# A change to a kernel

A Trainium2 kernel in Tile. Each change is traced through the code before it is run; then its result is given, and at the end why.

## The inputs

From the reference program:

~~~python
D_MODEL = 1024
BATCH = 1
SEQ = 256
DEPTH = 2
HEAD_DIM = 64
ROPE_THETA = 10000.0
BLOCK = 128
LN_EPS = 1e-5
POOL_WINDOWS = (2, 4, 8, 16)
POOL_GROUP = 64
POOL_WIDTH = len(POOL_WINDOWS) * POOL_GROUP
SWA_WINDOW = 128
SWA_Q_HEADS = 12
SWA_KV_HEADS = 4
SWA_Q_DIM = SWA_Q_HEADS * HEAD_DIM
SWA_KV_DIM = SWA_KV_HEADS * HEAD_DIM
DIL_PAIRS = ((128, 1), (512, 4), (2048, 16))
DIL_Q_HEADS = 8
DIL_KV_HEADS = 2
DIL_Q_DIM = DIL_Q_HEADS * HEAD_DIM
DIL_KV_DIM = DIL_KV_HEADS * HEAD_DIM
DIL_GROUP_IN = DIL_Q_DIM + 2 * DIL_KV_DIM
CONV_WIDTH = 512
CONV_K = 3
D_FF = 2816
N_EXPERTS = 8
TOP_K = 2
D_FF_EXPERT = 3584
MOE_BLOCK = 256
ALPHA = (2 * DEPTH) ** 0.25
BETA = (8 * DEPTH) ** -0.25
N_EVEN = (DEPTH + 1) // 2
N_ODD = DEPTH // 2
EVEN_IN = POOL_WIDTH + SWA_Q_DIM + 2 * SWA_KV_DIM
EVEN_MIX = POOL_WIDTH + SWA_Q_DIM
C_IN = len(DIL_PAIRS) * DIL_GROUP_IN
ODD_IN = C_IN + 3 * CONV_WIDTH
ODD_MIX = DIL_Q_DIM + CONV_WIDTH
~~~

The reference program's inputs, by name, type and shape:

~~~text
x: float32 [1, 256, 1024]
positions: int32 [1, 256]
ln_w: float32 [2, 2, 1024]
ln_b: float32 [2, 2, 1024]
even_w_in: float32 [1, 1024, 1536]
pool_w: float32 [1, 4, 64, 64]
pool_scale: float32 [1, 256]
swa_sinks: float32 [1, 12]
even_w_out: float32 [1, 1024, 1024]
ffn_w_gate: float32 [1, 1024, 2816]
ffn_w_up: float32 [1, 1024, 2816]
ffn_w_down: float32 [1, 2816, 1024]
odd_w_in: float32 [1, 1024, 3840]
conv_w: float32 [1, 3, 512]
odd_w_out: float32 [1, 1024, 1024]
router_w: float32 [1, 1024, 8]
moe_w_gate: float32 [1, 8, 1024, 3584]
moe_w_up: float32 [1, 8, 1024, 3584]
moe_w_down: float32 [1, 8, 3584, 1024]
~~~

## The kernel

This version passes the check below. Parts that the changes do not touch are left out, as marked.

~~~python
from contextlib import ExitStack
import numpy as np
import concourse.bass as bass
import concourse.tile as tile
from concourse import mybir
from concourse._compat import with_exitstack
from concourse.bass import ds
F32 = mybir.dt.float32
F32R = mybir.dt.float32r
BF16 = mybir.dt.bfloat16
I32 = mybir.dt.int32
AF = mybir.ActivationFunctionType
OP = mybir.AluOpType
AX = mybir.AxisListType
PSUM = bass.MemoryType.PSUM
T, D, HD = 256, 1024, 64
KC = D // 128
ALPHA = float((2 * 2) ** 0.25)
LN_EPS = 1e-5
F_DENSE, F_MOE, NE = 2816, 3584, 8
NFC = F_DENSE // 128
NCH = F_MOE // 512
PIECE = 2048
EVEN_PIECES, FFN_PIECES, ODD_PIECES = 10, NFC + NFC // 2, 19
MOE_BASE = EVEN_PIECES + FFN_PIECES + ODD_PIECES
OUT_BASE = MOE_BASE - 4
PER_EXPERT = NCH * 6
NPIECES = MOE_BASE + NE * PER_EXPERT + 6
NEG = -1e30
DILS = (1, 4, 16)
RAW1, RAW2, RAW3, AHEAD, HALVED = 2, 3, 6, 3, MOE_BASE + 4
FILL = [-2, -1, 0, 2, 7, 9]
LIMIT, UFROM = 6, 1
KEEP, FINE = (15, 15, 5, 8), 10
C_ID, C_IOTA, C_INV, C_RANK, C_FOLD, C_END = 0, 128, 256, 288, 296, 304
B_ID, B_TRI, B_ONE, B_MASK = 0, 128, 256, 384
M_EVA, M_EVB, M_ODA, M_ODB, M_END = 0, 128, 384, 768, 1536
def f32_consts():
    c = np.zeros((128, C_END), np.float32)
    c[:, C_ID:C_IOTA] = np.eye(128)
    c[:, C_IOTA:C_INV] = np.arange(128)
    c[:, C_INV:C_RANK] = np.float32(10000.0) ** (-np.arange(32, dtype=np.float32) / np.float32(32))
    c[:, C_RANK:C_FOLD] = 8 - np.arange(8)
    c[:16, C_FOLD:C_END] = np.tile(np.eye(8), (2, 1))
    return c
def bf16_consts():
    i = np.arange(128)[:, None]
    j = np.arange(128)[None, :]
    c = np.zeros((128, B_MASK + M_END), np.float32)
    c[:, B_ID:B_TRI] = np.eye(128)
    c[:, B_TRI:B_ONE] = i < j
    c[:, B_ONE:B_MASK] = 1.0
    m = c[:, B_MASK:]
    m[:, M_EVA:M_EVB] = np.where(j <= i, 0, NEG)
    m[:, M_EVB:M_EVB + 128] = np.where(i + 128 - j <= 127, 0, NEG)
    m[:, M_EVB + 128:M_ODA] = np.where(j <= i, 0, NEG)
    for g, dil in enumerate(DILS):
        own = np.where((j <= i) & ((i - j) % dil == 0), 0, NEG)
        d = i + 128 - j
        m[:, M_ODA + g * 128:M_ODA + g * 128 + 128] = own
        m[:, M_ODB + g * 256:M_ODB + g * 256 + 128] = np.where((d % dil == 0) & (d // dil <= 128), 0, NEG)
        m[:, M_ODB + g * 256 + 128:M_ODB + g * 256 + 256] = own
    return c
def windows():
    c = np.zeros((128, 4, 384), np.float32)
    s = np.arange(128)[:, None]
    for g, w in enumerate((2, 4, 8, 16)):
        for lo, hi, s0, t0 in ((0, 256, 0, 0), (256, 384, 128, 128)):
            t = np.arange(hi - lo)[None, :] + t0
            lag = t - s - s0
            mean = np.float32(1) / np.minimum(t + 1, w).astype(np.float32)
            c[:, g, lo:hi] = np.where((lag >= 0) & (lag < w), mean, 0) - (lag == 0)
    return c
@with_exitstack
def trunk(ctx, tc, stream, x_tok, x_t, pos, ln_w, ln_b, pool_bd, pool_sc, sinks, conv_w, router, cf, cb, windows,
          out, taps={}):
    nc = tc.nc
    def tap(name, ap):
        if name in taps:
            nc.gpsimd.dma_start(taps[name], ap)
    consts = ctx.enter_context(tc.tile_pool(name="consts", bufs=1))
    small = ctx.enter_context(tc.tile_pool(name="small", bufs=2))
    big = ctx.enter_context(tc.tile_pool(name="big", bufs=1))
    wsp = ctx.enter_context(tc.tile_pool(name="wsp", bufs=AHEAD + 1))
    wlp = ctx.enter_context(tc.tile_pool(name="wlp", bufs=AHEAD))
    raw1 = ctx.enter_context(tc.tile_pool(name="raw1", bufs=RAW1))
    early = ctx.enter_context(ExitStack())
    ep = early.enter_context(tc.tile_pool(name="early", bufs=1))
    ps1 = ctx.enter_context(tc.tile_pool(name="ps1", bufs=4, space=PSUM))
    wide = ctx.enter_context(ExitStack())
    ps2 = None
    def open_wide(pair):
        nonlocal ps2
        wide.close()
        ps2 = wide.enter_context(tc.tile_pool(name="ps2", bufs=2 if pair else 4, space=PSUM))
    def bank():
        return ps1.tile([128, 512], F32, name="bank")
    def bank2():
        return ps2.tile([128, 1024], F32, name="bank2")
    def acc():
        return ps2.tile([128, 512], F32, name="acc")
    def acc2():
        return [acc(), acc()]
    def big_tile(tag, pool=big):
        return pool.tile([128, KC * T], F32R, name=tag)
    def tok(i):
        return slice(i * 128, (i + 1) * 128)
    def split(hi, lo, src):
        nc.scalar.copy(hi, src)
        nc.vector.tensor_sub(lo, src, hi.bitcast(F32))
    class Weights:
        def __init__(self):
            self.order = list(range(MOE_BASE + 4))
            for s in range(1, NE * NCH):
                self.order += [MOE_BASE + 6 * s + j for j in range(6)]
            self.order += [MOE_BASE + 6 * NE * NCH + j for j in (4, 5)]
            self.raw, self.split, self.owner = {}, {}, {}
            self.free = {(raw1, "raw"): RAW1}
            self.held = 0
            self.limit = LIMIT
            self.taken = self.used = 0
            self.at_hi = self.at_lo = (0, 0)
        def slot(self, dt=F32):
            pool = next(p for p in self.free if self.free[p])
            self.free[pool] -= 1
            return pool, pool[0].tile([128, PIECE], dt, name="raw", tag=pool[1])
        def load(self):
            k = len(self.owner)
            self.owner[k], self.raw[k] = self.slot()
            self.fetch(k, range(2))
        def fetch(self, k, parts, of=2):
            w = PIECE // of
            for q in parts:
                c = slice(q * w, (q + 1) * w)
                nc.sync.dma_start(self.raw[k][:, c], stream[self.order[k]][:, c])
        def top_up(self):
            while len(self.owner) < len(self.order) and sum(self.free.values()) > self.held:
                self.load()
        def lend(self, tag):
            self.free[big, tag] = 1
            self.top_up()
        def hold(self, n):
            self.held += n
            self.top_up()
        def borrow(self):
            self.held -= 1
            return self.slot(F32R)
        def give_back(self, pool):
            self.free[pool] += 1
            self.top_up()
        def units(self, k):
            if k == 0:
                return 4
            return 2 if k < HALVED or k >= len(self.order) - FINE else 1
        def cut(self, at):
            k, q = at
            w = PIECE // self.units(k)
            return slice(q * w, (q + 1) * w)
        def step(self, at):
            k, q = at
            return (k, q + 1) if q + 1 < self.units(k) else (k + 1, 0)
        def hi(self, ahead=AHEAD):
            k, q = self.at_hi
            if k not in self.raw or k - self.used > ahead or k >= self.limit:
                return False
            if q == 0:
                self.split[k] = [wsp.tile([128, PIECE], F32R, name="wh"), None]
            c = self.cut(self.at_hi)
            nc.scalar.copy(self.split[k][0][:, c], self.raw[k][:, c])
            self.at_hi = self.step(self.at_hi)
            return True
        def lo(self):
# ... lines 173 to 175 left out
            if q == 0:
                if k == MOE_BASE - 1:
                    wl = big_tile("xth")
                else:
                    wl = (ep if k < OUT_BASE and k % 4 == 3 else wlp).tile([128, PIECE], F32R, name="wl")
# ... lines 181 to 188 left out
            return True
        def pump(self, n=1, full=False):
            for _ in range(n):
                self.hi(AHEAD if full else AHEAD - 1)
                k = self.at_lo[0]
                if k - self.used < AHEAD - 1 if k >= MOE_BASE else self.step(self.at_lo) != self.at_hi:
                    self.lo()
        def take(self, n):
            while self.at_lo <= (self.taken, self.units(self.taken) - 1):
                if self.at_lo == self.at_hi:
                    assert self.hi()
                assert self.lo()
            wh, wl = self.split[self.taken]
            self.taken += 1
            if n is None:
                return wh, wl
            return (wh.rearrange("p (k n) -> p k n", n=n), wl.rearrange("p (k n) -> p k n", n=n))
        def drop(self, pump=1):
            self.split.pop(self.used)
            if self.used == MOE_BASE - 1:
                self.lend("xth")
            self.used += 1
            self.pump(pump * self.units(self.used))
    dummy = consts.tile([128, 1], F32, name="dummy")
    def warm(func, after):
        nc.scalar.activation(dummy, after[:, :1], func, bias=eps, scale=0.0)
    def mm3(o, ah, al, bh, bl, start, stop):
        nc.tensor.matmul(o, ah, bh, start=start, stop=False)
        nc.tensor.matmul(o, al, bh, start=False, stop=False)
        nc.tensor.matmul(o, ah, bl, start=False, stop=stop)
    def keep(n):
        b = bank()
        for _ in range(n):
            nc.tensor.matmul(b[:, :384], identb, cbf, start=True, stop=True)
    W = Weights()
    x = consts.tile([128, 2, D], F32, name="x")
    cst = consts.tile([128, C_END], F32, name="cst")
    cbf = consts.tile([128, B_MASK], BF16, name="cbf")
    masks = ep.tile([128, M_END], BF16, name="masks")
    identf = cst[:, C_ID:C_IOTA]
    identb = cbf[:, B_ID:B_TRI]
    posi = small.tile([128, 2], I32, name="posi")
    psc = small.tile([128, 2], F32, name="psc")
    pbd = ep.tile([128, 2, 128], F32, name="pbd")
    snk = ep.tile([128, 12], F32, name="snk")
    nsnk = ep.tile([128, 12], F32, name="nsnk")
    cw = ep.tile([128, 4, 3], F32, name="cw")
    rw = consts.tile([128, KC, NE], F32, name="rw")
    eps = consts.tile([128, 1], F32, name="eps")
    xth, xtl = [big_tile(t).rearrange("p (k t) -> p k t", t=T) for t in ("xth", "xtl")]
    mh, ml = [big_tile(t).rearrange("p (k t) -> p k t", t=T) for t in ("mh", "ml")]
    ones_row = consts.tile([1, 128], F32, name="ones_row")
    nc.vector.memset(eps, LN_EPS)
    nc.vector.memset(ones_row, 1.0)
    def rope(pool, src, i, heads, is_q):
        n = heads * HD
        t = 3 if is_q else 0
        s4 = src.rearrange("p (h a f) -> p h a f", a=2, f=32)
        r = pool.tile([128, 512], F32, name="rope_r", tag="p")
        w = pool.tile([128, 512], F32, name="rope_w", tag="pt")
        r4 = r[:, :n].rearrange("p (h a f) -> p h a f", a=2, f=32)
        w4 = w[:, :n].rearrange("p (h a f) -> p h a f", a=2, f=32)
        nc.vector.tensor_mul(r4, s4, tab[:, i, t, None, None, :].to_broadcast([128, heads, 2, 32]))
        for a in range(2):
            nc.vector.tensor_mul(w4[:, :, a], s4[:, :, 1 - a],
                                 tab[:, i, t + 2 - a, None, :].to_broadcast([128, heads, 32]))
        nc.vector.tensor_add(r[:, :n], r[:, :n], w[:, :n])
        return r[:, :n].rearrange("p (h d) -> p h d", d=HD)
    def split_q(pool, q, heads):
        qs = pool.tile([128, 8, 2, HD], F32R, name="qs")
        split(qs[:, :heads, 0], qs[:, :heads, 1], q)
        return qs
    def flip_q(qs, i, heads, qt, h0):
        for c in range(0, heads, 4):
            b = bank()
            for h in range(4):
                nc.tensor.transpose(b[:, h * 128:(h + 1) * 128],
                                    qs[:, c + h].rearrange("p a d -> p (a d)").bitcast(F32), identf)
            nc.scalar.copy(qt[:, h0 + c:h0 + c + 4, tok(i)], b.rearrange("p (h t) -> p h t", t=128))
    def split_k(pool, k, heads):
        ks = pool.tile([128, 2, heads, 2, HD], F32R, name="ks")
        kb = k[:, :, None, :].to_broadcast([128, heads, 2, HD])
        split(ks[:, 0, :heads], ks[:, 1, :heads], kb)
        return ks
    def flip_k(ks, i, heads, kth, ktl, h0):
        for s, dst in enumerate((kth, ktl)):
            b = bank()
            for h in range(heads):
                nc.tensor.transpose(b[:, h * 128:(h + 1) * 128],
                                    ks[:, s, h].rearrange("p a d -> p (a d)").bitcast(F32), identf)
            nc.scalar.copy(dst[:, h0:h0 + heads, tok(i)],
                           b[:, :heads * 128].rearrange("p (h t) -> p h t", t=128))
    def mix_scale(pool, o, rden, heads):
        os = pool.tile([128, heads * HD], F32, name="o_sb", bufs=1)
        for src, c, n in o:
            nc.vector.tensor_mul(os[:, c:c + n].rearrange("p (h d) -> p h d", d=HD),
                                 src.rearrange("p (h d) -> p h d", d=HD),
                                 rden[:, c // HD:(c + n) // HD, None].to_broadcast([128, n // HD, HD]))
        return os
    def mix_flip(os, i, heads):
        for c in range(0, heads // 2, 4):
            m = min(4, heads // 2 - c)
            b = bank()
            for k in range(m):
                nc.tensor.transpose(b[:, k * 128:(k + 1) * 128], os[:, (c + k) * 128:(c + k + 1) * 128], identf)
            split(mh[:, c:c + m, tok(i)], ml[:, c:c + m, tok(i)],
                  b[:, :m * 128].rearrange("p (k t) -> p k t", t=128))
    def load_ln(layer, which, wb=None):
        if wb is None:
            wb = ep.tile([128, 2, D], F32, name="ln_wb")
        for a, src in enumerate((ln_w, ln_b)):
            row = src[layer, which]
            nc.sync.dma_start(wb[:, a], bass.AP(tensor=row.tensor, offset=row.offset, ap=[[0, 128], [1, D]]))
        return wb
    class Norm:
        def __init__(self, i, wb):
            self.i, self.wb = i, wb
            self.st = small.tile([128, 2, 6], F32, name="ln_st")
        def add(self, h, o):
            z = x[:, self.i, h * 512:(h + 1) * 512]
            nc.vector.scalar_tensor_tensor(z, z, ALPHA, o, op0=OP.mult, op1=OP.add)
            self.stat(h)
        def stat(self, h):
            nc.vector.bn_stats(self.st[:, h], x[:, self.i, h * 512:(h + 1) * 512])
        def finish(self):
            self.mv = small.tile([128, 2], F32, name="ln_mv")
            nc.vector.bn_aggr(self.mv, self.st)
            self.rs = small.tile([128, 1], F32, name="ln_rs")
            nc.scalar.activation(self.rs, self.mv[:, 1:2], AF.Sqrt, bias=eps)
        def centre(self, m):
            z = x[:, self.i, m]
            nc.vector.scalar_tensor_tensor(z, z, self.mv[:, 0:1], self.wb[:, 0, m], op0=OP.subtract, op1=OP.mult)
        def invert(self):
            nc.vector.reciprocal(self.rs, self.rs)
        def scale(self, m):
            z = x[:, self.i, m]
            nc.vector.scalar_tensor_tensor(z, z, self.rs, self.wb[:, 1, m], op0=OP.mult, op1=OP.add)
        def chunk(self, c):
            m = slice(c * 128, c * 128 + 256)
            self.centre(m)
            if c == 0:
                self.invert()
            self.scale(m)
        def flip(self, c):
            b = bank()
            for k in range(2):
                nc.tensor.transpose(b[:, k * 128:(k + 1) * 128],
                                    x[:, self.i, (c + k) * 128:(c + k + 1) * 128], identf)
            src = b[:, :256].rearrange("p (k t) -> p k t", t=128)
            hi, lo = xth[:, c:c + 2, tok(self.i)], xtl[:, c:c + 2, tok(self.i)]
            nc.scalar.copy(hi, src)
            self.late = lambda: nc.vector.tensor_sub(lo, src, hi.bitcast(F32))
        def to_xt(self):
            self.finish()
            for c in range(0, KC, 2):
                self.chunk(c)
                if c:
                    self.late()
                yield
                self.flip(c)
            self.late()
            yield
    def advance(gen, n=1):
        for _ in range(n):
            if gen is not None:
                next(gen, None)
    def finish(gen):
        for _ in gen:
            pass
    def proj_tok(o, piece, i, k0):
        wh, wl = piece
        for k in range(wh.shape[1]):
            mm3(o, xth[:, k0 + k, tok(i)], xtl[:, k0 + k, tok(i)], wh[:, k], wl[:, k],
                k0 + k == 0, k0 + k == KC - 1)
    def proj_feat(p, spread=False):
        wh, wl = p
        b = [bank(), bank()] if spread else [bank()] * 2
        o = [b[c][:, c * T:(c + 1) * T] for c in range(2)]
        steps = [(c, k) for k in range(KC) for c in range(2)] if spread else \
                [(c, k) for c in range(2) for k in range(KC)]
        for c, k in steps:
            s = slice(c * 128, (c + 1) * 128)
            mm3(o[c], wh[:, k, s], wl[:, k, s], xth[:, k], xtl[:, k], k == 0, k == KC - 1)
        return o
# ... lines 373 to 375 left out
        def mm(o, q, i, ks=range(4)):
            wh, wl = pieces[q]
            for k in ks:
                kk = 4 * (q % 2) + k
                mm3(o[q // 2], mh[:, kk, tok(i)], ml[:, kk, tok(i)], wh[:, k], wl[:, k], kk == 0, kk == KC - 1)
# ... lines 381 to 389 left out
    def pipeline(units, stages, after, fill=None):
        n, d = len(units), len(stages)
        live = [None] * n
        for t in range(n + d - 1):
            for s, stage in enumerate(stages):
                u = t - s
                if 0 <= u < n:
                    live[u] = stage(units[u], live[u])
                    if s == 0 and fill is not None:
                        fill(u)
                    if s == d - 1:
                        after(u)
    with tc.tile_pool(name="tmpp", bufs=1, side="right") as tmpp:
        xraw = tmpp.tile([128, KC, T], F32, name="xraw")
        def load_x(c):
            nc.sync.dma_start(xraw[:, c:c + 2], x_t[:, c:c + 2])
        def split_x(c):
            split(xth[:, c:c + 2], xtl[:, c:c + 2], xraw[:, c:c + 2])
        spin = tmpp.tile([128, 512], BF16, name="spin")
        nc.vector.memset(spin, 0.0)
        b = bank()
        for _ in range(KEEP[3]):
            nc.tensor.matmul(b, spin[:, :128], spin, start=True, stop=True)
        for k in range(2):
            W.owner[k], W.raw[k] = W.slot()
        load_x(0)
        W.fetch(0, range(0, 2), 4)
# ... lines 417 to 419 left out
        W.fetch(1, range(0, 1))
        load_x(6)
        W.fetch(1, range(1, 2))
        nc.sync.dma_start(cst, cf)
        nc.sync.dma_start(posi, pos)
        nc.gpsimd.dma_start(cbf, cb[:, :B_MASK])
        nc.gpsimd.dma_start(masks, cb[:, B_MASK:])
        for c in range(0, KC, 2):
            split_x(c)
            for _ in range(2 if c < 4 else 1):
                W.hi()
                W.lo()
        tab = ep.tile([128, 2, 6, 32], F32, name="tab")
        posf = tmpp.tile([128, 2], F32, name="posf")
        nc.vector.tensor_copy(posf, posi)
        ang = tmpp.tile([128, 2, 32], F32, name="ang")
        for i in range(2):
            nc.vector.tensor_scalar(ang[:, i], cst[:, C_INV:C_RANK], posf[:, i:i + 1], None, op0=OP.mult)
        turn = tmpp.tile([128, 2, 32], F32, name="turn")
        nc.vector.tensor_scalar(turn, ang, float(np.float32(1 / (2 * np.pi))), None, op0=OP.mult)
        nc.vector.tensor_scalar(turn, turn, 12582912.0, None, op0=OP.add)
        nc.vector.tensor_scalar(turn, turn, -12582912.0, None, op0=OP.add)
        for part in (-6.28125, -0.0019350051879882812, -3.019916050561733e-07):
            nc.vector.scalar_tensor_tensor(ang, turn, part, ang, op0=OP.mult, op1=OP.add)
        nc.vector.tensor_scalar(ang, ang, 3.1415925, -3.1415925, op0=OP.min, op1=OP.max)
        nc.scalar.activation(tab[:, :, 1, :], ang, AF.Sin)
        nc.vector.tensor_scalar(turn, ang, -1.0, None, op0=OP.mult)
        nc.vector.tensor_tensor(ang, ang, turn, op=OP.max)
        nc.vector.tensor_scalar(ang, ang, -1.0, float(np.float32(np.pi / 2)), op0=OP.mult, op1=OP.add)
        nc.scalar.activation(tab[:, :, 0, :], ang, AF.Sin)
        warm(AF.Exp, tab[:, 0, 0])
        nc.vector.tensor_scalar(tab[:, :, 2, :], tab[:, :, 1, :], -1.0, None, op0=OP.mult)
        nc.vector.tensor_scalar(tab[:, :, 3:6, :], tab[:, :, 0:3, :], HD ** -0.5, None, op0=OP.mult)
        W.hi(), W.hi(), W.lo(), W.lo()
        open_wide(False)
        kvb = acc2()
        for j in range(2):
# ... lines 457 to 459 left out
            W.drop(0)
    nc.sync.dma_start(pbd, pool_bd)
    nc.sync.dma_start(psc, pool_sc)
    nc.sync.dma_start(snk, bass.AP(tensor=sinks.tensor, offset=sinks.offset, ap=[[0, 128], [1, 12]]))
    nc.sync.dma_start(cw, conv_w)
    nc.sync.dma_start(rw, router)
    nc.sync.dma_start(x, x_tok.rearrange("(i p) d -> p i d", p=128))
    with tc.tile_pool(name="ev1", bufs=1) as e1, tc.tile_pool(name="ev2", bufs=2) as e2:
        wb = load_ln(0, 0)
        win = e1.tile([128, 4, 384], F32, name="win")
        nc.sync.dma_start(win, windows)
        qt = e1.tile([128, 12, T], F32R, name="qt")
        kth = e1.tile([128, 4, T], F32R, name="kth")
        ktl = e1.tile([128, 4, T], F32R, name="ktl")
        v = e1.tile([128, 2, 4, HD], F32, name="v")
# ... lines 475 to 501 left out
        u_tok = e1.tile([128, 2, T], F32, name="u_tok")
        dif = e1.tile([128, 2 * T], F32, name="dif")
        pool_w = W.take(256)
        def ev_fill(u):
            if u < 2:
                flip_q(qs[u], u, 4, qt, 8)
                b = bank()
                proj_tok(b[:, :256], pool_w, u, 0)
                nc.scalar.copy(u_tok[:, u], b[:, :256])
                if u == 1:
                    W.drop(0)
        nc.vector.tensor_scalar(nsnk, snk, -1.0, None, op0=OP.mult)
        nms, dens = [[e2.tile([128, 12], F32, name=f"{nm}{i}", bufs=1) for i in range(2)] for nm in ("nm", "den")]
        outs, mixes = {}, {}
        def ev_scores(un, _):
# ... lines 517 to 531 left out
            p = e2.tile([128, 4, 256], F32, name="p", tag="p")
# ... lines 533 to 537 left out
        def ev_flip(un, p):
            i, hq = un
            pt = e2.tile([128, 8, 128], F32, name="pt", tag="pt")
            for c in range(i + 1):
                pb = bank()
                for j in range(4):
                    a, k = divmod(4 * c + j, i + 1)
                    nc.tensor.transpose(pb[:, j * 128:(j + 1) * 128], p[:, a, k * 128:(k + 1) * 128], identf)
                eng = nc.vector.tensor_copy if c == 0 else nc.scalar.copy
                eng(pt[:, 4 * c:4 * c + 4].rearrange("p c t -> p (c t)"), pb)
            return pt
        def ev_values(un, pt):
            i, hq = un
            if hq == 0:
                outs[i] = [bank(), bank()]
            for a in range(4):
                h = 4 * hq + a
                o = outs[i][h // 8][:, h % 8 * HD:h % 8 * HD + HD]
                for k in range(i + 1):
                    nc.tensor.matmul(o, pt[:, a * (i + 1) + k], v[:, k, h // 3], start=k == 0, stop=k == i)
        def ev_after(u):
            if u % 3 == 2:
                i = u // 3
                es = e2.tile([128, 12], F32, name="es")
# ... lines 562 to 577 left out
            if u == 4:
# ... lines 579 to 582 left out
                pm = e1.tile([128, 2, T], F32, name="pm")
# ... lines 584 to 630 left out
    with tc.tile_pool(name="ffn", bufs=3) as fp:
# ... lines 632 to 634 left out
        def down(f, p, i, h):
            hh, hl = hs[f]
            n = slice(h * 512, (h + 1) * 512)
            mm3(o[i][h], hh[:, tok(i)], hl[:, tok(i)], p[0][:, f % 2, n], p[1][:, f % 2, n],
                f == 0, f == NFC - 1)
        def glu(b, i):
            sg = fp.tile([128, 128], F32, name="sgt", bufs=4)
            nc.scalar.activation(sg, b[:, :128], AF.Silu)
            nc.vector.tensor_mul(sg, sg, b[:, 128:256])
            return sg
        def flip_glu(pair):
            b = bank()
            for i, sg in enumerate(pair):
                nc.tensor.transpose(b[:, tok(i)], sg, identf)
            hh = fp.tile([128, T], F32R, name="hh", bufs=9)
            hl = fp.tile([128, T], F32R, name="hl", bufs=9)
            split(hh, hl, b[:, :T])
            hs.append((hh, hl))
        def part(p, ks):
            return [t[:, ks] for t in p]
# ... lines 655 to 693 left out
        for f in range(2, NFC):
# ... lines 695 to 699 left out
            sg = fp.tile([128, T], F32, name="sg")
            nc.scalar.activation(sg, g[0], AF.Silu)
            nc.vector.tensor_mul(sg, sg, g[1])
            hh = fp.tile([128, T], F32R, name="hh", bufs=9)
            hl = fp.tile([128, T], F32R, name="hl", bufs=9)
# ... lines 705 to 714 left out
        last = [W.take(D) for _ in range(2)]
# ... lines 716 to 733 left out
    with tc.tile_pool(name="od1", bufs=1) as e1, tc.tile_pool(name="od2", bufs=2) as e2:
        qt = e1.tile([128, 3, 8, T], F32R, name="qt")
        kth = e1.tile([128, 6, T], F32R, name="kth")
        ktl = e1.tile([128, 6, T], F32R, name="ktl")
        v = e1.tile([128, 2, 6, HD], F32, name="v")
        open_wide(False)
        late = []
        def ropes(i, g, kvb, qb):
            c = i * 256
            nc.scalar.copy(v[:, i, 2 * g:2 * g + 2].rearrange("p h d -> p (h d)"), kvb[:, c + 128:c + 256])
            ks = split_k(e2, rope(e2, kvb[:, c:c + 128], i, 2, False), 2)
            late.append(lambda: flip_k(ks, i, 2, kth, ktl, 2 * g))
            qs = split_q(e2, rope(e2, qb[i], i, 8, True), 8)
            late.append(lambda: flip_q(qs, i, 8, qt[:, g], 0))
# ... lines 748 to 785 left out
        def od_fill(u):
# ... lines 787 to 790 left out
            for f in (2 * FILL.index(u), 2 * FILL.index(u) + 1):
                if f % 3 == 0:
                    conv[0] = e2.tile([128, 3, T], F32, name="cv", tag="qs")
                t = conv[0][:, f % 3]
                nc.scalar.copy(t, b[f % 2])
                if f % 3 == 2:
# ... lines 797 to 799 left out
                    y = e2.tile([128, T], F32, name="cvy", bufs=1)
# ... lines 801 to 815 left out
        nms, dens = [[e2.tile([128, 8], F32, name=f"{nm}{i}", bufs=1) for i in range(2)] for nm in ("nm", "den")]
        outs, mixes = {}, {}
        def od_scores(un, _):
# ... lines 819 to 831 left out
            p = e2.tile([128, 3, 256], F32, name="p", tag="p")
            nc.scalar.activation(p[:, :, :nk], s3, AF.Exp, bias=nm[:, h:h + 1], accum_out=dens[i][:, h:h + 1])
            return p
        def blocks(i):
            return [(g, k) for g in range(3) for k in range(i + 1)]
        def od_flip(un, p):
            i, h = un
            pt = e2.tile([128, 6, 128], F32, name="pt", tag="pt")
            for c in range(0, 3 * (i + 1), 3):
                pb = bank()
                for j, (g, k) in enumerate(blocks(i)[c:c + 3]):
                    nc.tensor.transpose(pb[:, j * 128:(j + 1) * 128], p[:, g, k * 128:(k + 1) * 128], identf)
                eng = nc.vector.tensor_copy if c == 0 else nc.scalar.copy
                eng(pt[:, c:c + 3].rearrange("p c t -> p (c t)"), pb[:, :384])
            return pt
        def od_values(un, pt):
            i, h = un
            if h == 0:
                outs[i] = bank()
            for j, (g, k) in enumerate(blocks(i)):
                nc.tensor.matmul(outs[i][:, h * HD:(h + 1) * HD], pt[:, j], v[:, k, 2 * g + h // 4],
                                 start=j == 0, stop=j == 3 * (i + 1) - 1)
        def od_after(u):
            if u % 8 == 7:
                i = u // 8
                nc.vector.reciprocal(dens[i], dens[i])
                mixes[i] = mix_scale(e2, [(outs[i], 0, 512)], dens[i], 8)
            if u == 8:
                mix_flip(mixes[0], 0, 8)
            W.pump()
# ... lines 862 to 866 left out
    raw2 = ctx.enter_context(tc.tile_pool(name="raw2", bufs=RAW2, side="right"))
    rt = ctx.enter_context(tc.tile_pool(name="rt", bufs=1, side="right"))
    ln2 = ctx.enter_context(ExitStack())
    lp = ln2.enter_context(tc.tile_pool(name="ln2", bufs=1, side="right"))
    wb = load_ln(1, 0, lp.tile([128, 2, D], F32, name="ln_wb"))
    early.close()
    raw3 = ctx.enter_context(tc.tile_pool(name="raw3", bufs=RAW3))
    W.free[raw2, "raw"], W.free[raw3, "raw"] = RAW2, RAW3
    W.hold(2)
    mm, na, nb, oa, ob = proj_out(wb, lambda: None)
    ctx.enter_context(tc.manual_schedule())
    held = [W.borrow() for _ in range(2)]
    xkh, xkl = [t.rearrange("p (i d) -> p i d", i=2) for _, t in held]
    lgp = bank()
    lg0 = lgp[:, :2 * NE].rearrange("p (i e) -> p i e", e=NE)
    def route(norm, c):
        i = norm.i
        b = bank()
        for k in range(2):
            nc.tensor.transpose(b[:, tok(k)], x[:, i, (c + k) * 128:(c + k + 1) * 128], identf)
        xt = lp.tile([128, 2, 128], F32, name="xt", bufs=3)
        nc.scalar.copy(xt.rearrange("p k t -> p (k t)"), b[:, :256])
        def logits():
            for k in range(2):
                nc.tensor.matmul(lg0[:, i], xt[:, k], rw[:, c + k], start=c + k == 0, stop=c + k == KC - 1)
        return logits
    def split_tokens(i):
        split(xkh[:, i], xkl[:, i], x[:, i])
# ... lines 895 to 941 left out
    for _ in range(4):
        W.hi()
    tap("x3", x)
    if "stop" in taps:
        return
    def small3(name, dt=F32):
        return rt.tile([128, 2, NE], dt, name=name)
    def bc(a):
        return a[:, :, None].to_broadcast([128, 2, NE])
    lg = small3("lg")
    rank = cst[:, None, C_RANK:C_FOLD].to_broadcast([128, 2, NE])
    tops, hots = [], []
    for r in range(2):
        src = lg0 if r == 0 else lg
        m = rt.tile([128, 2], F32, name=f"top{r}")
        nc.vector.tensor_reduce(m, src, axis=AX.X, op=OP.max)
        eq = small3(f"eq{r}")
        nc.vector.tensor_tensor(eq, src, bc(m), op=OP.is_equal)
        nc.vector.tensor_mul(eq, eq, rank)
        best = rt.tile([128, 2], F32, name=f"best{r}")
        nc.vector.tensor_reduce(best, eq, axis=AX.X, op=OP.max)
        hot = small3(f"hot{r}")
        nc.vector.tensor_tensor(hot, eq, bc(best), op=OP.is_equal)
        if r == 0:
            nc.vector.scalar_tensor_tensor(lg, hot, -3.0e38, lg0, op0=OP.mult, op1=OP.add)
        tops.append(m)
        hots.append(hot)
    sel = small3("sel", BF16)
    nc.vector.tensor_add(sel, hots[0], hots[1])
    psb = bank()
    tri, ones = cbf[:, B_TRI:B_ONE], cbf[:, B_ONE:B_MASK]
    nc.tensor.matmul(psb[:, 0:8], tri, sel[:, 0], start=True, stop=True)
    nc.tensor.matmul(psb[:, 8:16], ones, sel[:, 0], start=True, stop=False)
    nc.tensor.matmul(psb[:, 8:16], tri, sel[:, 1], start=False, stop=True)
    nc.tensor.matmul(psb[:, 16:24], ones, sel[:, 0], start=True, stop=False)
    nc.tensor.matmul(psb[:, 16:24], ones, sel[:, 1], start=False, stop=True)
    keep(KEEP[2])
    off = small3("off")
    nc.vector.tensor_scalar(off, sel, -1000.0, 1000.0, op0=OP.mult, op1=OP.add)
    gt = rt.tile([128, 2, 2], F32, name="gt")
    nc.vector.tensor_sub(gt[:, 1], tops[1], tops[0])
    nc.scalar.activation(gt[:, 1], gt[:, 1], AF.Exp)
    warm(AF.Silu, gt[:, 1])
    slot = small3("slot")
    nc.vector.tensor_add(slot, off, psb[:, :16].rearrange("p (i e) -> p i e", e=NE))
    iota = cst[:, C_IOTA:C_INV]
    class Gather:
        def __init__(self, pool, e0, n, base, tiles):
            self.n, w = n, n * 128
            self.w = w
            self.pool = pool
            self.oh = pool.tile([128, 2, n, 128], F32R, name="oh", bufs=1)
            for i in range(2):
                for e in range(n):
                    nc.vector.tensor_scalar(self.oh[:, i, e], iota, slot[:, i, ds(e0 + e, 1)], -float(base),
                                            op0=OP.subtract, op1=OP.is_equal)
            if tiles:
                self.xg = [t.rearrange("p (k s) -> p k s", s=w) for t in tiles]
            else:
                self.xg = [pool.tile([128, KC, w], F32R, name=f"xg{a}", bufs=1) for a in range(2)]
        def half(self, c, a, b, copy):
            w, per = self.w, 512 // self.w
            src = (xkh, xkl)[a]
            for k in range(per):
                for i in range(2):
                    nc.tensor.matmul(b[:, k * w:(k + 1) * w], src[:, i, (c + k) * 128:(c + k + 1) * 128],
                                     self.oh[:, i].rearrange("p e s -> p (e s)"), start=i == 0, stop=i == 1)
            copy(self.xg[a][:, c:c + per], b.rearrange("p (k s) -> p k s", s=w))
        def part(self, c):
            self.half(c, 0, bank(), nc.scalar.copy)
            self.half(c, 1, bank(), nc.vector.tensor_copy)
        def back(self):
            n = self.n
            b = bank()
            for e in range(n):
                for i in range(2):
                    c = e * 2 + i
                    nc.tensor.transpose(b[:, c * 128:(c + 1) * 128], self.oh[:, i, e].bitcast(F32), identf)
            self.oht = self.pool.tile([128, n, 2, 128], F32R, name="oht", bufs=1)
            nc.scalar.copy(self.oht, b[:, :n * 256].rearrange("p (e i t) -> p e i t", e=n, i=2))
    def half_proj(b, p, j, xh, xl):
        for k in range(4):
            kk = 4 * j + k
            mm3(b, xh[:, kk], xl[:, kk], p[0][:, k], p[1][:, k], kk == 0, kk == KC - 1)
    def flip_h(pool, h):
        b = bank()
        for k in range(4):
            nc.tensor.transpose(b[:, k * 128:(k + 1) * 128], h[:, k * 128:(k + 1) * 128], identf)
        hh = pool.tile([128, 4, 128], F32R, name="hh")
        hl = pool.tile([128, 4, 128], F32R, name="hl")
        split(hh, hl, b.rearrange("p (k t) -> p k t", t=128))
        return hh, hl
    def down_half(y, ht, j, n, p):
        if j == 0 or len(y) == 2:
            p = [t.rearrange("p (k n) -> p k n", n=512) if j == 0 else
                 t.rearrange("p (g k n) -> p k g n", g=2, n=256) for t in p]
            groups = [(y[j], p)]
        else:
            p = [t.rearrange("p (g k n) -> p g k n", g=2, n=256) for t in p]
            groups = [(y[1 + g][:, :256], [t[:, g] for t in p]) for g in range(2)]
        for o, (ph, pl) in groups:
            for c in range(4):
                mm3(o, ht[0][:, c], ht[1][:, c], ph[:, c], pl[:, c], n == 0 and c == 0, n == NCH - 1 and c == 3)
            yield
    def split_y(yh, yl, y):
        for h in range(2):
            m = slice(h * 512, (h + 1) * 512)
            split(yh[:, m], yl[:, m], y[h])
    def combine(ys, oht, gcol):
        yh, yl = ys
        for i in range(2):
            for h in range(2):
                m = slice(h * 512, (h + 1) * 512)
                b = bank()
                nc.tensor.matmul(b, oht[:, i], yh[:, m], start=True, stop=False)
                nc.tensor.matmul(b, oht[:, i], yl[:, m], start=False, stop=True)
                nc.vector.scalar_tensor_tensor(x[:, i, m], b, gcol(i), x[:, i, m], op0=OP.mult, op1=OP.add)
    ln2.close()
    moe = ctx.enter_context(ExitStack())
    m2 = moe.enter_context(tc.tile_pool(name="mo2", bufs=2, side="right"))
    ga = Gather(m2, 0, 2, 0, [big_tile(t) for t in ("mh", "ml")])
# ... lines 1063 to 1069 left out
    most = rt.tile([128, 1], F32, name="most")
    nc.vector.tensor_reduce(most, psb[:, 16:24], axis=AX.X, op=OP.max)
    mosti = rt.tile([128, 1], I32, name="mosti")
# ... lines 1073 to 1075 left out
    def gates():
        nc.vector.tensor_scalar(gt[:, 0], gt[:, 1], 1.0, None, op0=OP.add)
        nc.vector.reciprocal(gt[:, 0], gt[:, 0])
        nc.vector.tensor_mul(gt[:, 1], gt[:, 1], gt[:, 0])
        nc.vector.tensor_mul(gate, hots[0], bc(gt[:, 0]))
        nc.vector.tensor_mul(hots[1], hots[1], bc(gt[:, 1]))
        nc.vector.tensor_add(gate, gate, hots[1])
        nc.scalar.activation(x, x, AF.Copy, scale=ALPHA)
    def spread(a, h):
        m = slice(h * 512, (h + 1) * 512)
        b = bank()
        nc.tensor.matmul(b, ones_row, rows[:, a, m], start=True, stop=True)
        nc.scalar.copy(wb[:, a, m], b)
# ... lines 1089 to 1091 left out
    for e, n in [(e, n) for e in range(NE) for n in range(NCH)]:
        xh, xl = [t[:, :, tok(e % 2)] for t in gathers[e // 2].xg]
        gu = []
        for a in range(2):
# ... lines 1096 to 1100 left out
            if a == 0:
                h = m2.tile([128, 512], F32, name="h", bufs=1)
# ... lines 1103 to 1128 left out
        if prev is not None:
            finish(down_half(y, pht, 1, pn, W.take(None)))
            W.drop()
            if pn == NCH - 1:
                yb = W.borrow()
                yh, yl = yb[1][:, :D], yb[1][:, D:]
                split_y(yh, yl, y)
                todo = ((yh, yl), gathers[pe // 2].oht[:, pe % 2], lambda i, pe=pe: gate[:, i, pe:pe + 1])
        prev = (e, n, ht)
        if (e, n) == (NE - 2, 0):
            rows = big_tile("mh").bitcast(F32)[:1].rearrange("p (a d) -> p a d", a=2)
            for a, src in enumerate((ln_w, ln_b)):
                nc.sync.dma_start(rows[:, a], src[1, 1][None, :])
            wb = big_tile("ml").bitcast(F32).rearrange("p (a d) -> p a d", a=2)
        if (e, n) == (5, NCH - 1):
            for pool, _ in held:
                W.give_back(pool)
        if e % 4 == 1 and n == 1:
            W.hold(2)
        if n == 3:
            W.hold(1)
        if e and e % 4 == 0 and n == 0:
            for pool, _ in lent:
                W.give_back(pool)
    st = rt.tile([128, 2, 4, 6], F32, name="st")
    yb = W.borrow()
    yh, yl = yb[1][:, :D], yb[1][:, D:]
    e, n, ht = prev
    oht = gathers[e // 2].oht[:, e % 2]
    def stats(c, w):
        for q in range(c // 256, (c + w) // 256):
            for i in range(2):
                nc.vector.bn_stats(st[:, i, q], x[:, i, q * 256:(q + 1) * 256])
    def merge(c, w):
        m = slice(c, c + w)
        for i in range(2):
            b = bank()
            nc.tensor.matmul(b[:, :w], oht[:, i], yh[:, m], start=True, stop=False)
            nc.tensor.matmul(b[:, :w], oht[:, i], yl[:, m], start=False, stop=True)
            nc.vector.scalar_tensor_tensor(x[:, i, m], b[:, :w], gate[:, i, e:e + 1], x[:, i, m],
                                           op0=OP.mult, op1=OP.add)
        stats(c, w)
# ... lines 1171 to 1173 left out
    last = down_half(y, ht, 1, n, W.take(None))
    parts = [slice(512, 768), slice(768, D)]
    next(last)
    merge(0, 512)
    split(yh[:, parts[0]], yl[:, parts[0]], y[1][:, :256])
    next(last)
    split(yh[:, parts[1]], yl[:, parts[1]], y[2][:, :256])
    warm(AF.Sqrt, ht[0][:, 0].bitcast(F32))
# ... lines 1182 to 1184 left out
    moe.close()
    with tc.If(nmost > 128), tc.tile_pool(name="ov", bufs=1) as ov:
        with tc.For_i(0, NE, 1) as e:
            ga = Gather(ov, e, 1, 128, None)
            for c in range(0, KC, 4):
                ga.part(c)
            ga.back()
            y = acc2()
            def get(w, at):
                raw = raw2.tile([128, PIECE], F32, name="raw", tag="raw")
                wh = wsp.tile([128, PIECE], F32R, name="wh")
                wl = wlp.tile([128, PIECE], F32R, name="wl")
                nc.sync.dma_start(raw, stream[ds(e * PER_EXPERT + at, 1)])
                split(wh, wl, raw)
                return [t.rearrange("p (k n) -> p k n", n=w) if w else t for t in (wh, wl)]
            for n in range(NCH):
                at = MOE_BASE + 6 * n
                b = [bank(), bank()]
                for j in range(4):
                    half_proj(b[j // 2], get(512, at + j), j % 2, ga.xg[0], ga.xg[1])
                h = ov.tile([128, 512], F32, name="h")
# ... lines 1206 to 1210 left out
            yb = raw1.tile([128, PIECE], F32R, name="raw", tag="raw")
# ... lines 1212 to 1217 left out
        norm.st = st[:, norm.i]
# ... lines 1219 to 1229 left out
def pack(w, n):
    k, c = w.shape
    per = PIECE // n
    v = w.reshape(k // (128 * per), per, 128, c // n, n)
    return v.transpose(3, 0, 2, 1, 4).reshape(-1, 128, PIECE)
# ... lines 1235 to 1237 left out
    at = 0
    def put(v):
        nonlocal at
        s[at:at + len(v)] = v
        at += len(v)
# ... lines 1243 to 1301 left out
def kernel(**inputs):
# ... lines 1303 to 1307 left out
    args = [nc.dram_tensor(k, a.shape, mybir.dt.from_np(a.dtype), kind="ExternalInput").ap()
            for k, a in arrays.items()]
    o = nc.dram_tensor("out_0_dram", (1, T, D), F32, kind="ExternalOutput").ap()
# ... lines 1311 to 1315 left out
~~~

## The check

Each version is built for the chip and then run in the instruction-level simulator with its race detector on. The run must end, and the outputs must be finite and agree with the reference within bounds. A version can fail by a data race, a semaphore race, a deadlock, NaN or inf, wrong values, a read of memory that it has not written, or a refusal by the build. The simulator fills memory that was never written with NaN and refuses most reads of bytes that still belong to an earlier tile. Tile gives a tile its slot at its first write; tiles of one tag take their slots in the order in which the code first writes them, while other ready work may be reordered; a deadlock over slots is found when the kernel is built.

## Change 1, to the kernel above

~~~diff
--- before.py
+++ after.py
@@ -28,20 +28,18 @@
 NPIECES = MOE_BASE + NE * PER_EXPERT + 6
 NEG = -1e30
 DILS = (1, 4, 16)
-RAW1, RAW2, RAW3, AHEAD, HALVED = 2, 3, 6, 3, MOE_BASE + 4
+RAW1, RAW2, RAW3, AHEAD, HALVED = 2, 3, 7, 3, MOE_BASE + 4
 FILL = [-2, -1, 0, 2, 7, 9]
 LIMIT, UFROM = 6, 1
 KEEP, FINE = (15, 15, 5, 8), 10
-C_ID, C_IOTA, C_INV, C_RANK, C_FOLD, C_END = 0, 128, 256, 288, 296, 304
-B_ID, B_TRI, B_ONE, B_MASK = 0, 128, 256, 384
+C_ID, C_RANK, C_INV, C_END = 0, 128, 136, 168
+B_ID, B_TRI, B_ONE, B_IOTA, B_MASK = 0, 128, 256, 384, 512
 M_EVA, M_EVB, M_ODA, M_ODB, M_END = 0, 128, 384, 768, 1536
 def f32_consts():
     c = np.zeros((128, C_END), np.float32)
-    c[:, C_ID:C_IOTA] = np.eye(128)
-    c[:, C_IOTA:C_INV] = np.arange(128)
-    c[:, C_INV:C_RANK] = np.float32(10000.0) ** (-np.arange(32, dtype=np.float32) / np.float32(32))
-    c[:, C_RANK:C_FOLD] = 8 - np.arange(8)
-    c[:16, C_FOLD:C_END] = np.tile(np.eye(8), (2, 1))
+    c[:, C_ID:C_RANK] = np.eye(128)
+    c[:, C_INV:C_END] = np.float32(10000.0) ** (-np.arange(32, dtype=np.float32) / np.float32(32))
+    c[:, C_RANK:C_INV] = 8 - np.arange(8)
     return c
 def bf16_consts():
     i = np.arange(128)[:, None]
@@ -49,7 +47,8 @@
     c = np.zeros((128, B_MASK + M_END), np.float32)
     c[:, B_ID:B_TRI] = np.eye(128)
     c[:, B_TRI:B_ONE] = i < j
-    c[:, B_ONE:B_MASK] = 1.0
+    c[:, B_ONE:B_IOTA] = 1.0
+    c[:, B_IOTA:B_MASK] = np.arange(128)
     m = c[:, B_MASK:]
     m[:, M_EVA:M_EVB] = np.where(j <= i, 0, NEG)
     m[:, M_EVB:M_EVB + 128] = np.where(i + 128 - j <= 127, 0, NEG)
@@ -120,8 +119,8 @@
             self.limit = LIMIT
             self.taken = self.used = 0
             self.at_hi = self.at_lo = (0, 0)
-        def slot(self, dt=F32):
-            pool = next(p for p in self.free if self.free[p])
+        def slot(self, dt=F32, last=False):
+            pool = [p for p in self.free if self.free[p]][-1 if last else 0]
             self.free[pool] -= 1
             return pool, pool[0].tile([128, PIECE], dt, name="raw", tag=pool[1])
         def load(self):
@@ -144,7 +143,7 @@
             self.top_up()
         def borrow(self):
             self.held -= 1
-            return self.slot(F32R)
+            return self.slot(F32R, True)
         def give_back(self, pool):
             self.free[pool] += 1
             self.top_up()
@@ -222,10 +221,11 @@
             nc.tensor.matmul(b[:, :384], identb, cbf, start=True, stop=True)
     W = Weights()
     x = consts.tile([128, 2, D], F32, name="x")
-    cst = consts.tile([128, C_END], F32, name="cst")
-    cbf = consts.tile([128, B_MASK], BF16, name="cbf")
+    cst = consts.tile([128, C_INV], F32, name="cst")
+    iota = consts.tile([128, B_MASK - B_IOTA], BF16, name="iota")
+    cbf = ep.tile([128, B_IOTA], BF16, name="cbf")
     masks = ep.tile([128, M_END], BF16, name="masks")
-    identf = cst[:, C_ID:C_IOTA]
+    identf = cst[:, C_ID:C_RANK]
     identb = cbf[:, B_ID:B_TRI]
     posi = small.tile([128, 2], I32, name="posi")
     psc = small.tile([128, 2], F32, name="psc")
@@ -233,13 +233,10 @@
     snk = ep.tile([128, 12], F32, name="snk")
     nsnk = ep.tile([128, 12], F32, name="nsnk")
     cw = ep.tile([128, 4, 3], F32, name="cw")
-    rw = consts.tile([128, KC, NE], F32, name="rw")
     eps = consts.tile([128, 1], F32, name="eps")
     xth, xtl = [big_tile(t).rearrange("p (k t) -> p k t", t=T) for t in ("xth", "xtl")]
     mh, ml = [big_tile(t).rearrange("p (k t) -> p k t", t=T) for t in ("mh", "ml")]
-    ones_row = consts.tile([1, 128], F32, name="ones_row")
     nc.vector.memset(eps, LN_EPS)
-    nc.vector.memset(ones_row, 1.0)
     def rope(pool, src, i, heads, is_q):
         n = heads * HD
         t = 3 if is_q else 0
@@ -420,10 +417,13 @@
         W.fetch(1, range(0, 1))
         load_x(6)
         W.fetch(1, range(1, 2))
-        nc.sync.dma_start(cst, cf)
+        nc.sync.dma_start(cst, cf[:, :C_INV])
+        inv = tmpp.tile([128, C_END - C_INV], F32, name="inv")
+        nc.sync.dma_start(inv, cf[:, C_INV:])
         nc.sync.dma_start(posi, pos)
-        nc.gpsimd.dma_start(cbf, cb[:, :B_MASK])
+        nc.gpsimd.dma_start(cbf, cb[:, :B_IOTA])
         nc.gpsimd.dma_start(masks, cb[:, B_MASK:])
+        nc.gpsimd.dma_start(iota, cb[:, B_IOTA:B_MASK])
         for c in range(0, KC, 2):
             split_x(c)
             for _ in range(2 if c < 4 else 1):
@@ -434,7 +434,7 @@
         nc.vector.tensor_copy(posf, posi)
         ang = tmpp.tile([128, 2, 32], F32, name="ang")
         for i in range(2):
-            nc.vector.tensor_scalar(ang[:, i], cst[:, C_INV:C_RANK], posf[:, i:i + 1], None, op0=OP.mult)
+            nc.vector.tensor_scalar(ang[:, i], inv, posf[:, i:i + 1], None, op0=OP.mult)
         turn = tmpp.tile([128, 2, 32], F32, name="turn")
         nc.vector.tensor_scalar(turn, ang, float(np.float32(1 / (2 * np.pi))), None, op0=OP.mult)
         nc.vector.tensor_scalar(turn, turn, 12582912.0, None, op0=OP.add)
@@ -462,7 +462,6 @@
     nc.sync.dma_start(psc, pool_sc)
     nc.sync.dma_start(snk, bass.AP(tensor=sinks.tensor, offset=sinks.offset, ap=[[0, 128], [1, 12]]))
     nc.sync.dma_start(cw, conv_w)
-    nc.sync.dma_start(rw, router)
     nc.sync.dma_start(x, x_tok.rearrange("(i p) d -> p i d", p=128))
     with tc.tile_pool(name="ev1", bufs=1) as e1, tc.tile_pool(name="ev2", bufs=2) as e2:
         wb = load_ln(0, 0)
@@ -869,6 +868,11 @@
     ln2 = ctx.enter_context(ExitStack())
     lp = ln2.enter_context(tc.tile_pool(name="ln2", bufs=1, side="right"))
     wb = load_ln(1, 0, lp.tile([128, 2, D], F32, name="ln_wb"))
+    rw = lp.tile([128, KC, NE], F32, name="rw")
+    nc.sync.dma_start(rw, router)
+    cbf = lp.tile([128, B_IOTA], BF16, name="cbf")
+    nc.gpsimd.dma_start(cbf, cb[:, :B_IOTA])
+    identb = cbf[:, B_ID:B_TRI]
     early.close()
     raw3 = ctx.enter_context(tc.tile_pool(name="raw3", bufs=RAW3))
     W.free[raw2, "raw"], W.free[raw3, "raw"] = RAW2, RAW3
@@ -944,21 +948,21 @@
     tap("x3", x)
     if "stop" in taps:
         return
-    def small3(name, dt=F32):
-        return rt.tile([128, 2, NE], dt, name=name)
+    def small3(name, dt=F32, pool=rt):
+        return pool.tile([128, 2, NE], dt, name=name)
     def bc(a):
         return a[:, :, None].to_broadcast([128, 2, NE])
-    lg = small3("lg")
-    rank = cst[:, None, C_RANK:C_FOLD].to_broadcast([128, 2, NE])
+    lg = small3("lg", pool=lp)
+    rank = cst[:, None, C_RANK:C_INV].to_broadcast([128, 2, NE])
     tops, hots = [], []
     for r in range(2):
         src = lg0 if r == 0 else lg
         m = rt.tile([128, 2], F32, name=f"top{r}")
         nc.vector.tensor_reduce(m, src, axis=AX.X, op=OP.max)
-        eq = small3(f"eq{r}")
+        eq = small3(f"eq{r}", pool=lp)
         nc.vector.tensor_tensor(eq, src, bc(m), op=OP.is_equal)
         nc.vector.tensor_mul(eq, eq, rank)
-        best = rt.tile([128, 2], F32, name=f"best{r}")
+        best = lp.tile([128, 2], F32, name=f"best{r}")
         nc.vector.tensor_reduce(best, eq, axis=AX.X, op=OP.max)
         hot = small3(f"hot{r}")
         nc.vector.tensor_tensor(hot, eq, bc(best), op=OP.is_equal)
@@ -966,17 +970,17 @@
             nc.vector.scalar_tensor_tensor(lg, hot, -3.0e38, lg0, op0=OP.mult, op1=OP.add)
         tops.append(m)
         hots.append(hot)
-    sel = small3("sel", BF16)
+    sel = small3("sel", BF16, lp)
     nc.vector.tensor_add(sel, hots[0], hots[1])
     psb = bank()
-    tri, ones = cbf[:, B_TRI:B_ONE], cbf[:, B_ONE:B_MASK]
+    tri, ones = cbf[:, B_TRI:B_ONE], cbf[:, B_ONE:B_IOTA]
     nc.tensor.matmul(psb[:, 0:8], tri, sel[:, 0], start=True, stop=True)
     nc.tensor.matmul(psb[:, 8:16], ones, sel[:, 0], start=True, stop=False)
     nc.tensor.matmul(psb[:, 8:16], tri, sel[:, 1], start=False, stop=True)
     nc.tensor.matmul(psb[:, 16:24], ones, sel[:, 0], start=True, stop=False)
     nc.tensor.matmul(psb[:, 16:24], ones, sel[:, 1], start=False, stop=True)
     keep(KEEP[2])
-    off = small3("off")
+    off = small3("off", pool=lp)
     nc.vector.tensor_scalar(off, sel, -1000.0, 1000.0, op0=OP.mult, op1=OP.add)
     gt = rt.tile([128, 2, 2], F32, name="gt")
     nc.vector.tensor_sub(gt[:, 1], tops[1], tops[0])
@@ -984,7 +988,6 @@
     warm(AF.Silu, gt[:, 1])
     slot = small3("slot")
     nc.vector.tensor_add(slot, off, psb[:, :16].rearrange("p (i e) -> p i e", e=NE))
-    iota = cst[:, C_IOTA:C_INV]
     class Gather:
         def __init__(self, pool, e0, n, base, tiles):
             self.n, w = n, n * 128
@@ -995,10 +998,7 @@
                 for e in range(n):
                     nc.vector.tensor_scalar(self.oh[:, i, e], iota, slot[:, i, ds(e0 + e, 1)], -float(base),
                                             op0=OP.subtract, op1=OP.is_equal)
-            if tiles:
-                self.xg = [t.rearrange("p (k s) -> p k s", s=w) for t in tiles]
-            else:
-                self.xg = [pool.tile([128, KC, w], F32R, name=f"xg{a}", bufs=1) for a in range(2)]
+            self.xg = [t.rearrange("p (k s) -> p k s", s=w) for t in tiles]
         def half(self, c, a, b, copy):
             w, per = self.w, 512 // self.w
             src = (xkh, xkl)[a]
@@ -1136,13 +1136,15 @@
                 todo = ((yh, yl), gathers[pe // 2].oht[:, pe % 2], lambda i, pe=pe: gate[:, i, pe:pe + 1])
         prev = (e, n, ht)
         if (e, n) == (NE - 2, 0):
+            aux = W.borrow()[1].bitcast(F32)
+            ones_row = aux[:1, :128]
+            nc.vector.memset(ones_row, 1.0)
             rows = big_tile("mh").bitcast(F32)[:1].rearrange("p (a d) -> p a d", a=2)
             for a, src in enumerate((ln_w, ln_b)):
                 nc.sync.dma_start(rows[:, a], src[1, 1][None, :])
             wb = big_tile("ml").bitcast(F32).rearrange("p (a d) -> p a d", a=2)
-        if (e, n) == (5, NCH - 1):
-            for pool, _ in held:
-                W.give_back(pool)
+        if (e, n) == (NE - 3, 4):
+            W.hold(1)
         if e % 4 == 1 and n == 1:
             W.hold(2)
         if n == 3:
@@ -1150,7 +1152,7 @@
         if e and e % 4 == 0 and n == 0:
             for pool, _ in lent:
                 W.give_back(pool)
-    st = rt.tile([128, 2, 4, 6], F32, name="st")
+    st = aux[:, 256:304].rearrange("p (i q s) -> p i q s", i=2, q=4)
     yb = W.borrow()
     yh, yl = yb[1][:, :D], yb[1][:, D:]
     e, n, ht = prev
@@ -1185,7 +1187,8 @@
     moe.close()
     with tc.If(nmost > 128), tc.tile_pool(name="ov", bufs=1) as ov:
         with tc.For_i(0, NE, 1) as e:
-            ga = Gather(ov, e, 1, 128, None)
+            xb = raw1.tile([128, PIECE], F32R, name="raw", tag="raw")
+            ga = Gather(ov, e, 1, 128, [xb[:, :KC * 128], xb[:, KC * 128:]])
             for c in range(0, KC, 4):
                 ga.part(c)
             ga.back()
~~~

### Trace

1. The hunks, in order.
- Constants: `RAW3` goes from 6 to 7; `C_ID, C_RANK, C_INV, C_END` = 0, 128, 136, 168; `B_IOTA` = 384, `B_MASK` = 512.
- `f32_consts`, `bf16_consts`: iota moves to `cb[:, 384:512]`; the fold columns go.
- `slot(last)`, `borrow`: borrowed tiles come from the last pool with a free slot.
- Tiles: `cst` is [128,136]; new bf16 `iota` in `consts`; `cbf` [128,384] in `ep`; `rw` and `ones_row` leave `consts`.
- Prologue: new `inv` in `tmpp`; split loads of `cf` and `cb`; `ang` reads `inv`.
- Early `rw` load removed.
- After `load_ln(1, 0)`: `rw` and a second `cbf` in `lp`; `identb` rebound.
- Router temporaries `lg`, `eq`, `best`, `sel`, `off` move to `lp`.
- `Gather` always takes `tiles`.
- Expert loop: `aux` borrowed at (6,0) with `ones_row`; `give_back` of `held` at (5,6) removed; `hold(1)` at (5,4).
- `st` becomes `aux[:, 256:304]`.
- Overflow branch: `xb` from `raw1`, tag "raw".

2. Constant layout. `cst` takes `cf[:, :136]`: identity in 0:128, rank in 128:136 (8 values). `inv` takes `cf[:, 136:168]`, 32 columns, the width of `ang[:, i]`. `cbf` takes `cb[:, :384]`, `iota` takes `cb[:, 384:512]`, and `masks` takes `cb[:, 512:]`, 1536 columns. All three `cb` loads are on GpSimd, which the Trainium skill, "DMA: Bandwidth & Descriptors", names as the queue that can cast. In `keep`, `b[:, :384]` still matches a 384-wide `cbf`.

3. Is bf16 `iota` exact and legal? Integers 0..127 need 7 bits, and bf16 holds 8 significant bits. The instruction is `tensor_scalar(oh, iota, slot, -base)` on VectorE, with an SBUF stream, an fp32 pointer scalar and an immediate. The ALU works in fp32, so `iota - slot == -base` gives the same one-hots as before.

4. Which `cbf` does `keep` see? It is a closure over `trunk`'s variables, so calls after the rebinding use the `lp` copy, and the rebinding precedes `early.close()`. The printed readers `tri`, `ones` and `keep(KEEP[2])` come before `ln2.close()`. So do `route` (`rw`) and `slot = off + psb`, the last printed readers of `off` and `sel`. Lines 1063 onward are partly left out; a use of `cbf`, `identb`, `rw` or `sel` there cannot be seen.

5. Slot accounting. `free` has keys in this order: raw1 (2), `(big,"xtl")` (lent), `(big,"xth")` (lent), raw2 (3), raw3 (7).
- Holds: 2 before `held`; 2 at (1,1) and (5,1); 1 at each n == 3; the new 1 at (5,4).
- The hold at (5,3) served the borrow made at trip (6,0) for `pe` = 5. The new hold at (5,4) serves `aux` in the same trip.
- The hold at (7,3) serves the final `yb`.
- `top_up` loads only while free exceeds `held`, so a held slot is reserved once raw pieces drain.

Removing the give-back keeps two slots out for good. That leaves the stream one slot richer until (5,6) and two poorer afterwards, counting `aux`. Of 14 slots, `xkh`, `xkl`, `aux`, `yb` and two `lent` take six, and eight remain for an `AHEAD` of 3.

6. Does the overflow branch find its slots? Inside the `If`, `xb` and `yb` use raw1 (2 slots) and `get` uses raw2 (3 slots). `xkh` and `xkl` are read there by `Gather.half`. `aux` is read after it through `norm.st = st[:, norm.i]`. These three are live across the branch.
- At `W.hold(2)` raw3 has just gained 7 free slots. `top_up` takes from the first pool with room, so it fills raw1, raw2 and then raw3, down to 2 free.
- Both remaining slots are in raw3, and `borrow` takes the last pool, so `xkh` and `xkl` sit in raw3.
- `xb` is last read in `half_proj`. `yb` is written after the n loop, so one trip needs at most two raw1 slots.

7. Where does `aux` sit? At (6,0) loads prefer the first free pool, so the slots left free by holds drift to the last pools, and `borrow` takes the last. That places `aux` in raw3 or raw2. No cycle follows in the branch with `aux` in raw3.

8. Shapes of `xb`. With n = 1, w = 128 and `KC * 128` = 1024, each half rearranges to [128, 8, 128], the former `xg` shape. `part(0)` and `part(4)` write `xg[a][:, 0:4]` and `[:, 4:8]` for both a, so all 2048 columns are written before `half_proj` reads them.

9. Contents of `aux`.
- `ones_row` is partition 0, columns 0:128, set by the memset at (6,0).
- `spread` also reads `rows` and `wb`, first bound in that same block, so its calls come later, and it picks up the new name.
- As `lhsT`, `ones_row` is an fp32 [1,128] view at partition 0, matching fp32 `rows`.
- `st` is columns 256:304 = 2·4·6 = 48 elements, disjoint from `ones_row`.
- `merge(0, 512)` writes q = 0, 1; the merges for q = 2, 3 are in left-out lines that the change does not touch.
- The write goes through `.bitcast(F32)` on an F32R tile, the form `rows` and `wb` use, and no consumer reads it as F32R.

10. Neighbours and ordering. The new memset runs on VectorE with no tensor input and is ordered to the `spread` matmul by Tile's tile dependencies. The removed give-back carried no instruction of its own; it only released later loads, which now take other slots.

11. Space. `raw3` grows by 2048·4 = 8192 B per partition. A part sum during the router, per partition:
- `big` 4·8, `wsp` 4·8, `wlp` 3·8, raw1 16, raw2 24, raw3 56 and `x` 8 KiB come to 192 KiB = 196608 B.
- `lp`: `ln_wb` 8192, `xt` 3·1024, `rw` 256, `cbf` 768, five 64 B-class temporaries and two `best`, about 12700 B.
- `cst` 544, `iota` 256, with `small` and `rt` about 1 KiB.
- The total is near 211200 B. The Trainium skill, "SBUF — State Buffer", gives about 208 KiB = 212992 B usable.

In the expert phase `lp` is replaced by `m2`: `oh` 2048, `oht` 2048, `h` 2048, `hh` and `hl` 2·2·2048 = 8192, together 14336 B. With 196608 that is 210944, plus about 1500 B of constants and `rt`, near 212400 B. That is under the limit by a few hundred bytes. Tiles in the left-out lines and padding cannot be added. In the branch, `ov` holds `oh` 1024, `oht` 1024, `h` 2048 and `hh`, `hl` 4096, well below `m2`.

12. Weighing. Indices, dtypes and first writes close in steps 2 to 4, 8 and 9. The riskiest access is the read of `xkh` and `xkl` across the branch beside the raw1 and raw2 allocations. It is closed by `return self.slot(F32R, True)` together with the dropped give-back. The leading residual risk is a refusal for space, since the printed tiles leave only a few hundred bytes. A slot deadlock from the unseen borrow lines ranks second. Neither follows from the printed lines, so the forecast is a pass.

Verdict before the run: it passes the check (chance of passing: 62 in 100).

### Result

The version passed the check.

## Why change 1 passed

A near version deadlocked:

~~~text
DeadlockException: Deadlock detected!
Tile raw_11608 (needed by I-11609, InstTensorCopy from kernel.py::108) is waiting for a slot of tag 'raw' (without tag= or offset=, a tile's tag is its name) of pool 'raw3' (bufs=7); all of that tag's slots are held by aux_10669, raw_10179, raw_11516, raw_11557, raw_11605, raw_4588, raw_4589.
Tile raw_11630 (needed by I-11631, InstDMACopy from kernel.py::134) is waiting for a slot of tag 'raw' (without tag= or offset=, a tile's tag is its name) of pool 'raw1' (bufs=2); all of that tag's slots are held by raw_11426, raw_11449.
If the tiles on a line above must be live at the same time, raise bufs= for their tag or give some of them another tag.
[cut]
~~~

From that version to this one:

~~~diff
--- before.py
+++ after.py
@@ -1137,6 +1137,5 @@
         prev = (e, n, ht)
         if (e, n) == (NE - 2, 0):
-            pool, tag = held[0][0]
-            aux = pool.tile([128, PIECE], F32, name="aux", tag=tag)
+            aux = W.borrow()[1].bitcast(F32)
             ones_row = aux[:1, :128]
             nc.vector.memset(ones_row, 1.0)
@@ -1145,4 +1144,6 @@
                 nc.sync.dma_start(rows[:, a], src[1, 1][None, :])
             wb = big_tile("ml").bitcast(F32).rearrange("p (a d) -> p a d", a=2)
+        if (e, n) == (NE - 3, 4):
+            W.hold(1)
         if e % 4 == 1 and n == 1:
             W.hold(2)
~~~

The weak place is `aux`, a raw slot taken at `(NE - 2, 0)` and never returned, since `st` lives in it to the end. `top_up` loads while `sum(self.free.values()) > self.held`, so where the count `W.free` stands above the pools' real slots, a tile can be asked for that has to wait for a slot. This rule comes from the code.

The near version built `aux` with `pool.tile(..., tag=tag)` in the pool of `held[0]`, without lowering `W.free`. No give-back of `held` remains, so that pool's count stood one above its real slots.

The message shows it. All 7 slots of 'raw3' are held by `aux_10669`, by `raw_4588` and `raw_4589` (likely `xkh` and `xkl`, read again in the overflow branch) and by four others. An eighth tile, `raw_11608`, waits. Its first write is a tensor copy, likely the `split` into a borrowed `yb`. The load into `raw_11630` waits on 'raw1', likely because the stalled copy blocks the draining of raw pieces.

Here `aux = W.borrow()[1].bitcast(F32)` goes through `slot`, which runs `self.free[pool] -= 1`. `W.hold(1)` at `(NE - 3, 4)`, three trips earlier, makes `top_up` leave a slot free and balances `self.held -= 1`. The borrow without the hold: not run. The pass is the simulator's and settles nothing about the chip.

The trace in hindsight. Step 5 decided it: the hold at (5,4) is matched to the borrow of `aux`. The 14 slots (2+1+1+3+7) and the six kept out recount correctly. Its "one slot richer until (5,6)" is false from (5,4) on, where the new hold reserves that slot. Its key order is likely false too: `lend("xth")` adds its key when piece `MOE_BASE - 1` is dropped, likely in or after the last `proj_out`, when raw2 and raw3 are already in `free`. `borrow` would then take `xth` before raw3 whenever it is free, a place that step 7 leaves out.

Step 11's 192 KiB recounts correctly (32+32+24+16+24+56+8 = 192), but its "near 212400 B" rests on a guessed 1500 B and on left-out tiles.

Step 9 is false at "`spread` also reads `rows` and `wb`, first bound in that same block": `spread` writes `wb`, and `wb` is bound earlier by `load_ln`. `rows` alone carries the conclusion. Step 4 misplaces the last printed reader of `sel`, which is the `off` line and not `slot`; both come before `ln2.close()`.

Step 5's two `lent` slots, step 7's placement of `aux`, step 4's later readers and step 9's merges for q = 2, 3 rested on left-out lines or a guess. The result settles space, slot deadlock and those reads for the build and the simulator. The near message supports step 6: likely `xkh` and `xkl` in 'raw3'.

To carry over. When a change takes a long-lived tile from a pool tag whose slots the kernel counts itself (`W.free`, `W.held`), check that the allocation lowers that count and that a matching hold comes earlier. Then count the tiles of the tag live at the peak against `bufs`.
